# Decode attention score products: all cached key pages multiplied on GpSimd through three product buffers, with a separate product buffer for the new key on the Vector engine

A Trainium2 kernel in raw Bass, reviewed for correctness before it was run.

## The reference

~~~python
import math
import jax, jax.numpy as jnp
from jax import lax
import numpy as np
D_MODEL = 1024
BATCH = 1
SEQ = 512
DEPTH = 2
DEC_BATCH = 8
DEC_SEQ = 1
PAST_LEN = 2048
PAGE_SIZE = 128
N_A_LAYERS = DEPTH // 2
N_B_LAYERS = DEPTH - N_A_LAYERS
H_A = 4
DK_A = D_MODEL // 2 // H_A
DV_A = D_MODEL // H_A
QK_A = H_A * DK_A
VW_A = H_A * DV_A
GATE_RANK = 16
GATE_TAU = 16.0
GLA_CHUNK = 32
IN_A = 2 * QK_A + 2 * VW_A + GATE_RANK
H_B = 8
DH_B = D_MODEL // (2 * H_B)
DV_B = 2 * DH_B
KW_B = H_B * 2 * DH_B
VW_B = H_B * DV_B
Q_BLOCK = 128
N_EXPERTS = 16
N_GROUPS = 4
EXPERTS_PER_GROUP = N_EXPERTS // N_GROUPS
TOP_K = 2
D_FF_EXPERT = D_MODEL // 2
DEEPNORM_ALPHA = (2.0 * DEPTH) ** 0.25
DEEPNORM_BETA = (8.0 * DEPTH) ** -0.25
LN_EPS = 1e-5
RMS_EPS = 1e-6
NEG_BIG = -1e30
kernel_name = 'yoco_gla_diffattn_grouped_moe_step'
def layer_norm(x, g, b):
    xf = x.astype(jnp.float32)
    mu = jnp.mean(xf, axis=-1, keepdims=True)
    var = jnp.mean(jnp.square(xf - mu), axis=-1, keepdims=True)
    y = (xf - mu) * lax.rsqrt(var + LN_EPS) * g.astype(jnp.float32) + b.astype(jnp.float32)
    return y.astype(x.dtype)
def rms_norm(x, g):
    xf = x.astype(jnp.float32)
    y = xf * lax.rsqrt(jnp.mean(jnp.square(xf), axis=-1, keepdims=True) + RMS_EPS) * g.astype(jnp.float32)
    return y.astype(x.dtype)
def modulate(x, shift, scale):
    return x * (1.0 + scale[:, None, :]) + shift[:, None, :]
def alibi_slopes():
    return jnp.asarray([2.0 ** (-8.0 * (i + 1) / H_B) for i in range(H_B)], jnp.float32)
def gla_project(xm, w_in, w_gate_up, b_gate):
    n, t, _ = xm.shape
    p = xm @ w_in
    q, k, v, r, gd = jnp.split(p, [QK_A, 2 * QK_A, 2 * QK_A + VW_A, 2 * QK_A + 2 * VW_A], axis=-1)
    g = jax.nn.log_sigmoid(gd @ w_gate_up + b_gate) / GATE_TAU
    heads = lambda a: a.reshape(n, t, H_A, -1).transpose(0, 2, 1, 3)
    return heads(q) * (DK_A ** -0.5), heads(k), heads(v), heads(g), r.reshape(n, t, H_A, DV_A)
def gla_chunked(q, k, v, g, s0):
    b_, h_, t_, _ = q.shape
    nc = t_ // GLA_CHUNK
    to_chunks = lambda a: a.reshape(b_, h_, nc, GLA_CHUNK, a.shape[-1]).transpose(2, 0, 1, 3, 4)
    causal = jnp.tril(jnp.ones((GLA_CHUNK, GLA_CHUNK), bool))[:, :, None]
    def step(s, xs):
        qc, kc, vc, gc = xs
        cum = jnp.cumsum(gc, axis=2)
        inter = jnp.einsum('bhtk,bhkv->bhtv', qc * jnp.exp(cum), s)
        diff = cum[:, :, :, None, :] - cum[:, :, None, :, :]
        decay = jnp.exp(jnp.where(causal, diff, -jnp.inf))
        attn = jnp.einsum('bhtk,bhsk,bhtsk->bhts', qc, kc, decay)
        intra = jnp.einsum('bhts,bhsv->bhtv', attn, vc)
        last = cum[:, :, -1:, :]
        s_new = jnp.exp(last[:, :, 0])[..., None] * s + jnp.einsum('bhsk,bhsv->bhkv', kc * jnp.exp(last - cum), vc)
        return s_new, inter + intra
    s_fin, o = lax.scan(step, s0, (to_chunks(q), to_chunks(k), to_chunks(v), to_chunks(g)))
    o = o.transpose(1, 2, 0, 3, 4).reshape(b_, h_, t_, DV_A)
    return o, s_fin
def gla_recurrent(q, k, v, g, s0):
    def step(s, xs):
        qt, kt, vt, gt = xs
        s = jnp.exp(gt)[..., None] * s + kt[..., None] * vt[..., None, :]
        return s, jnp.einsum('bhk,bhkv->bhv', qt, s)
    mv = lambda a: jnp.moveaxis(a, 2, 0)
    s_fin, o = lax.scan(step, s0, (mv(q), mv(k), mv(v), mv(g)))
    return o.transpose(1, 2, 0, 3), s_fin
def gla_output(o, r, gn, w_o):
    n, _, t, _ = o.shape
    o = rms_norm(o.transpose(0, 2, 1, 3), gn) * jax.nn.silu(r)
    return o.reshape(n, t, VW_A) @ w_o
def diff_lambda(lq1, lk1, lq2, lk2, lam_init):
    f = lambda a: a.astype(jnp.float32)
    return jnp.exp(jnp.sum(f(lq1) * f(lk1))) - jnp.exp(jnp.sum(f(lq2) * f(lk2))) + lam_init
def diff_attn_prompt(q, k, v, lam):
    b_, t_ = q.shape[:2]
    nb = t_ // Q_BLOCK
    slopes = alibi_slopes()
    kf = k.astype(jnp.float32)
    k1, k2 = kf[..., :DH_B], kf[..., DH_B:]
    vf = v.astype(jnp.float32)
    kpos = jnp.arange(t_)
    qb = q.reshape(b_, nb, Q_BLOCK, H_B, 2 * DH_B).transpose(1, 0, 2, 3, 4)
    def block(xs):
        qblk, i = xs
        qf = qblk.astype(jnp.float32)
        qpos = i * Q_BLOCK + jnp.arange(Q_BLOCK)
        dist = (qpos[:, None] - kpos[None, :]).astype(jnp.float32)
        bias = jnp.where(dist >= 0, -slopes[:, None, None] * dist, -jnp.inf)
        p1 = jax.nn.softmax(jnp.einsum('bqhd,bkhd->bhqk', qf[..., :DH_B], k1) + bias, axis=-1)
        p2 = jax.nn.softmax(jnp.einsum('bqhd,bkhd->bhqk', qf[..., DH_B:], k2) + bias, axis=-1)
        return jnp.einsum('bhqk,bkhv->bqhv', p1 - lam * p2, vf)
    o = lax.map(block, (qb, jnp.arange(nb)))
    return o.transpose(1, 0, 2, 3, 4).reshape(b_, t_, H_B, DV_B)
def diff_attn_sample(q, k_new, v_new, cache_k, cache_v, page_table, lam):
    db, s_ = q.shape[:2]
    n_pages = page_table.shape[1]
    slopes = alibi_slopes()
    qf = q.astype(jnp.float32)
    q1, q2 = qf[..., :DH_B], qf[..., DH_B:]
    qpos = PAST_LEN + jnp.arange(s_)
    def online(m, l, a, s, vf):
        m_new = jnp.maximum(m, jnp.max(s, axis=-1))
        corr = jnp.exp(m - m_new)
        p = jnp.exp(s - m_new[..., None])
        return m_new, l * corr + jnp.sum(p, axis=-1), a * corr[..., None] + jnp.einsum('bhqk,bkhv->bhqv', p, vf)
    def update(carry, k, v, bias):
        m1, l1, a1, m2, l2, a2 = carry
        kf, vf = k.astype(jnp.float32), v.astype(jnp.float32)
        s1 = jnp.einsum('bqhd,bkhd->bhqk', q1, kf[..., :DH_B]) + bias
        s2 = jnp.einsum('bqhd,bkhd->bhqk', q2, kf[..., DH_B:]) + bias
        m1, l1, a1 = online(m1, l1, a1, s1, vf)
        m2, l2, a2 = online(m2, l2, a2, s2, vf)
        return (m1, l1, a1, m2, l2, a2)
    def page_step(carry, xs):
        phys, j = xs
        kpos = j * PAGE_SIZE + jnp.arange(PAGE_SIZE)
        dist = (qpos[:, None] - kpos[None, :]).astype(jnp.float32)
        bias = -slopes[:, None, None] * dist
        return update(carry, cache_k[phys], cache_v[phys], bias), None
    m0 = jnp.full((db, H_B, s_), NEG_BIG, jnp.float32)
    l0 = jnp.zeros((db, H_B, s_), jnp.float32)
    a0 = jnp.zeros((db, H_B, s_, DV_B), jnp.float32)
    carry, _ = lax.scan(page_step, (m0, l0, a0, m0, l0, a0), (page_table.T, jnp.arange(n_pages)))
    dist = (qpos[:, None] - qpos[None, :]).astype(jnp.float32)
    bias = jnp.where(dist >= 0, -slopes[:, None, None] * dist, -jnp.inf)
    m1, l1, a1, m2, l2, a2 = update(carry, k_new, v_new, bias)
    o = a1 / l1[..., None] - lam * (a2 / l2[..., None])
    return o.transpose(0, 2, 1, 3)
def diff_output(o, subln, lam_init, w_o):
    n, t = o.shape[:2]
    o = rms_norm(o, subln) * (1.0 - lam_init)
    return o.reshape(n, t, VW_B).astype(w_o.dtype) @ w_o
def shared_kv(x, c, w_ada_kv, b_ada_kv, w_kv):
    n, t, _ = x.shape
    sh, sc = jnp.split(c @ w_ada_kv + b_ada_kv, 2, axis=-1)
    kv = modulate(x, sh, sc) @ w_kv
    return kv[..., :KW_B].reshape(n, t, H_B, 2 * DH_B), kv[..., KW_B:].reshape(n, t, H_B, DV_B)
def moe_ffn(xm, w_router, b_router, w_gate, w_up, w_down):
    shp = xm.shape
    xt = xm.reshape(-1, D_MODEL)
    probs = jax.nn.softmax((xt @ w_router + b_router).astype(jnp.float32), axis=-1)
    pg = probs.reshape(-1, N_GROUPS, EXPERTS_PER_GROUP)
    gscore = jnp.sum(lax.top_k(pg, TOP_K)[0], axis=-1)
    gidx = jnp.argmax(gscore, axis=-1)
    in_group = jnp.take_along_axis(pg, gidx[:, None, None], axis=1)[:, 0]
    vals, idx = lax.top_k(in_group, TOP_K)
    wts = vals / jnp.sum(vals, axis=-1, keepdims=True)
    eidx = gidx[:, None] * EXPERTS_PER_GROUP + idx
    comb = jnp.sum(jax.nn.one_hot(eidx, N_EXPERTS, dtype=jnp.float32) * wts[..., None], axis=1).astype(xt.dtype)
    y = jnp.zeros_like(xt)
    for e in range(N_EXPERTS):
        h = jax.nn.silu(xt @ w_gate[e]) * (xt @ w_up[e])
        y = y + comb[:, e:e + 1] * (h @ w_down[e])
    return y.reshape(shp)
def setup_inputs(seed: int = 0) -> dict:
    key = jax.random.key(seed)
    ks = iter(jax.random.split(key, 48))
    nrm = lambda shape, scale: scale * jax.random.normal(next(ks), shape, jnp.float32)
    n_pages = PAST_LEN // PAGE_SIZE
    n_pool = (DEC_BATCH * n_pages * 5) // 4
    d_s = D_MODEL ** -0.5
    beta = DEEPNORM_BETA
    col_a = jnp.concatenate([jnp.ones((2 * QK_A,)), jnp.full((VW_A,), beta), jnp.ones((VW_A + GATE_RANK,))])
    col_kv = jnp.concatenate([jnp.ones((KW_B,)), jnp.full((VW_B,), beta)])
    perm = jax.random.permutation(next(ks), n_pool)[:DEC_BATCH * n_pages]
    return {
        'x_prompt': nrm((BATCH, SEQ, D_MODEL), 1.0),
        'x_sample': nrm((DEC_BATCH, DEC_SEQ, D_MODEL), 1.0),
        'c_prompt': nrm((BATCH, D_MODEL), 1.0),
        'c_sample': nrm((DEC_BATCH, D_MODEL), 1.0),
        'state_gla': nrm((N_A_LAYERS, DEC_BATCH, H_A, DK_A, DV_A), 0.5),
        'cache_k': nrm((n_pool, PAGE_SIZE, H_B, 2 * DH_B), 1.0),
        'cache_v': nrm((n_pool, PAGE_SIZE, H_B, DV_B), 1.0),
        'page_table': perm.reshape(DEC_BATCH, n_pages).astype(jnp.int32),
        'w_ada': nrm((DEPTH, D_MODEL, 6 * D_MODEL), 0.5 * d_s),
        'b_ada': nrm((DEPTH, 6 * D_MODEL), 0.02),
        'ln_mix_g': 1.0 + nrm((DEPTH, D_MODEL), 0.02),
        'ln_mix_b': nrm((DEPTH, D_MODEL), 0.02),
        'ln_ffn_g': 1.0 + nrm((DEPTH, D_MODEL), 0.02),
        'ln_ffn_b': nrm((DEPTH, D_MODEL), 0.02),
        'w_in_a': nrm((N_A_LAYERS, D_MODEL, IN_A), d_s) * col_a,
        'w_gate_up_a': nrm((N_A_LAYERS, GATE_RANK, QK_A), GATE_RANK ** -0.5),
        'b_gate_a': nrm((N_A_LAYERS, QK_A), 0.5),
        'gn_a': 1.0 + nrm((N_A_LAYERS, DV_A), 0.02),
        'w_o_a': nrm((N_A_LAYERS, VW_A, D_MODEL), beta * VW_A ** -0.5),
        'w_ada_kv': nrm((D_MODEL, 2 * D_MODEL), 0.5 * d_s),
        'b_ada_kv': nrm((2 * D_MODEL,), 0.02),
        'w_kv': nrm((D_MODEL, KW_B + VW_B), d_s) * col_kv,
        'w_q_b': nrm((N_B_LAYERS, D_MODEL, KW_B), d_s),
        'lam_q1': nrm((N_B_LAYERS, DH_B), 0.1),
        'lam_k1': nrm((N_B_LAYERS, DH_B), 0.1),
        'lam_q2': nrm((N_B_LAYERS, DH_B), 0.1),
        'lam_k2': nrm((N_B_LAYERS, DH_B), 0.1),
        'subln_b': 1.0 + nrm((N_B_LAYERS, DV_B), 0.02),
        'w_o_b': nrm((N_B_LAYERS, VW_B, D_MODEL), beta * VW_B ** -0.5),
        'w_router': nrm((D_MODEL, N_EXPERTS), d_s),
        'b_router': nrm((N_EXPERTS,), 0.01),
        'w_exp_gate': nrm((DEPTH, N_EXPERTS, D_MODEL, D_FF_EXPERT), d_s),
        'w_exp_up': nrm((DEPTH, N_EXPERTS, D_MODEL, D_FF_EXPERT), beta * d_s),
        'w_exp_down': nrm((DEPTH, N_EXPERTS, D_FF_EXPERT, D_MODEL), beta * D_FF_EXPERT ** -0.5),
    }
def reference(x_prompt, x_sample, c_prompt, c_sample, state_gla, cache_k, cache_v, page_table,
              w_ada, b_ada, ln_mix_g, ln_mix_b, ln_ffn_g, ln_ffn_b,
              w_in_a, w_gate_up_a, b_gate_a, gn_a, w_o_a,
              w_ada_kv, b_ada_kv, w_kv,
              w_q_b, lam_q1, lam_k1, lam_q2, lam_k2, subln_b, w_o_b,
              w_router, b_router, w_exp_gate, w_exp_up, w_exp_down):
    def run(x, c, prompt):
        n, t, _ = x.shape
        gla_states = []
        k_sh = None
        v_sh = None
        for l in range(DEPTH):
            sh1, sc1, g1, sh2, sc2, g2 = jnp.split(c @ w_ada[l] + b_ada[l], 6, axis=-1)
            xm = modulate(x, sh1, sc1)
            if l < N_A_LAYERS:
                q, k, v, g, r = gla_project(xm, w_in_a[l], w_gate_up_a[l], b_gate_a[l])
                if prompt:
                    s0 = jnp.zeros((n, H_A, DK_A, DV_A), x.dtype)
                    o, s_fin = gla_chunked(q, k, v, g, s0)
                else:
                    o, s_fin = gla_recurrent(q, k, v, g, state_gla[l])
                gla_states.append(s_fin)
                mix = gla_output(o, r, gn_a[l], w_o_a[l])
            else:
                lb = l - N_A_LAYERS
                lam_init = 0.8 - 0.6 * math.exp(-0.3 * l)
                lam = diff_lambda(lam_q1[lb], lam_k1[lb], lam_q2[lb], lam_k2[lb], lam_init)
                q = (xm @ w_q_b[lb]).reshape(n, t, H_B, 2 * DH_B) * (DH_B ** -0.5)
                if prompt:
                    o = diff_attn_prompt(q, k_sh, v_sh, lam)
                else:
                    o = diff_attn_sample(q, k_sh, v_sh, cache_k, cache_v, page_table, lam)
                mix = diff_output(o, subln_b[lb], lam_init, w_o_b[lb]).astype(x.dtype)
            x = layer_norm(DEEPNORM_ALPHA * x + g1[:, None, :] * mix, ln_mix_g[l], ln_mix_b[l])
            xm = modulate(x, sh2, sc2)
            ff = moe_ffn(xm, w_router, b_router, w_exp_gate[l], w_exp_up[l], w_exp_down[l])
            x = layer_norm(DEEPNORM_ALPHA * x + g2[:, None, :] * ff, ln_ffn_g[l], ln_ffn_b[l])
            if l == N_A_LAYERS - 1:
                k_sh, v_sh = shared_kv(x, c, w_ada_kv, b_ada_kv, w_kv)
        return x, jnp.stack(gla_states), k_sh, v_sh
    y_prompt, s_prompt, k_prompt, v_prompt = run(x_prompt, c_prompt, True)
    y_sample, s_sample, k_sample, v_sample = run(x_sample, c_sample, False)
    bp, tp = x_prompt.shape[:2]
    k_prompt_pages = k_prompt.reshape(bp, tp // PAGE_SIZE, PAGE_SIZE, H_B, 2 * DH_B)
    v_prompt_pages = v_prompt.reshape(bp, tp // PAGE_SIZE, PAGE_SIZE, H_B, DV_B)
    return (y_prompt, y_sample, s_prompt, s_sample, k_prompt_pages, v_prompt_pages, k_sample, v_sample)
_drawn_inputs = setup_inputs
def setup_inputs(seed=0):
    import zlib
    import numpy as np
    out = dict(_drawn_inputs(seed))
    spreads = {}
    factors = {'gn_a': 8.0,
     'lam_q1': 5.151,
     'lam_k1': 3.691,
     'lam_q2': 3.549,
     'lam_k2': 8.0,
     'subln_b': 87.381,
     'b_router': 8.0}
    for name, (base, spread) in spreads.items():
        noise = np.random.default_rng([zlib.crc32(name.encode()), seed]).standard_normal(out[name].shape)
        drawn = base * np.exp(spread * noise) if base else spread * noise
        out[name] = __import__('jax').numpy.asarray(drawn.astype(out[name].dtype))
    for name, factor in factors.items():
        out[name] = (out[name] * factor).astype(out[name].dtype)
    return out
~~~

## The kernel before

This version passed the check below.

Parts that the change does not touch are left out, as marked.

~~~python
import math
from contextlib import ExitStack, nullcontext
import numpy as np
import concourse.bass as bass
from concourse import mybir
F32 = mybir.dt.float32
I32 = mybir.dt.int32
ALU = mybir.AluOpType
ACT = mybir.ActivationFunctionType
AX = mybir.AxisListType
P = 128
D = 1024
KT = D // P
SEQ, NS = 512, 8
TOK = SEQ + NS
TILES = [(i, P) for i in range(SEQ // P)] + [(SEQ // P, NS)]
NTT = len(TILES)
PAST, PAGE = 2048, 128
PAGES = PAST // PAGE
HA, DKA, DVA, CH = 4, 128, 256, 32
HB, DHB, DVB = 8, 64, 128
NE, NG, EPG, FF = 16, 4, 4, 512
DEPTH = 2
ALPHA = (2.0 * DEPTH) ** 0.25
LN_EPS, RMS_EPS, NEG = 1e-5, 1e-6, -1e30
LAM_INIT = 0.8 - 0.6 * math.exp(-0.3 * 1)
TAU = 16.0
SLOT_TILES = (2 * TOK + NE * (P - 1)) // P
SLOTS = SLOT_TILES * P
MIN_PAIRS = (-(-2 * TOK // P) + 1) // 2
LAST = SLOT_TILES + 1
NVEC = 6 * DEPTH + 2
held = []
def m_semaphore(nc, name):
    s = nc.alloc_semaphore(name=name)
# ... lines 36 to 46 left out
def allocate(nc, ctx):
    m = Mem()
    def sb(name, shape, dt=F32):
        return ctx.enter_context(nc.sbuf_tensor(name, shape, dt))
# ... lines 51 to 68 left out
    m.ps = [ctx.enter_context(nc.psum_tensor(f"ps{i}", [P, 512], F32)) for i in range(8)]
    m.psd = lambda n: m.ps[n]
    m.modD = nc.dram_tensor("mod_rows", (NVEC, NS + 1, D), F32).ap()
    m.xmD = nc.dram_tensor("xm_rows", (TOK, D), F32).ap()
    m.yD = nc.dram_tensor("y_rows", (SLOTS, D), F32).ap()
    m.qsD = nc.dram_tensor("q_sample_rows", (NS, D), F32).ap()
    m.newD = [nc.dram_tensor(f"new_{n}_rows", (NS, D), F32).ap() for n in ("k", "v")]
    m.osD = nc.dram_tensor("o_sample_rows", (NS, D), F32).ap()
# ... lines 77 to 88 left out
def first_chunks(nc, ctx, m, name, src):
    m.wr = [view(m.W, u * 4096, KT, 512) for u in range(2)]
    return [(m.wr[c], src.rearrange("(p k) n -> p k n", k=KT)[:, :, c * 512:(c + 1) * 512],
             ctx.enter_context(m_semaphore(nc, f"{name}_w_in{c}"))) for c in range(2)]
def stage_constants(nc, ctx, m):
    s_z = ctx.enter_context(m_semaphore(nc, "const_filled"))
    s_id = ctx.enter_context(m_semaphore(nc, "ident_ok"))
# ... lines 96 to 117 left out
def stage_ada(nc, ctx, m, a):
    sem = lambda n: ctx.enter_context(m_semaphore(nc, n))
# ... lines 120 to 234 left out
def modulation_rows(sp, m, vec, v0, v1, done):
    sp.dma_start(m.mod[0:NS, 1, v0:v1, :], m.modD[vec + v0:vec + v1, 0:NS, :].rearrange("v b n -> b v n")).then_inc(done, 16)
    sp.dma_start(m.mod[:, 0, v0:v1, :], m.modD[vec + v0:vec + v1, NS, :].partition_broadcast(P)).then_inc(done, 16)
def stage_modulate(nc, ctx, m, name, vec, nvec, have=0, load_x=None, keep_rows=False, ahead=()):
    sem = lambda n: ctx.enter_context(m_semaphore(nc, f"{name}_{n}"))
# ... lines 240 to 242 left out
    with nc.Block() as block:
# ... lines 244 to 263 left out
        def _(v):
# ... lines 265 to 268 left out
            for i, r in TILES:
                kind = i // (NTT - 1)
                if i >= 2:
                    v.wait_ge(tr, i - 1)
                    if keep_rows:
                        v.wait_ge(rows_out[i % 2], 16 * (i // 2))
                nc.vector.scalar_tensor_tensor(out=xm[i % 2][0:r, :], in0=m.mod[0:r, kind, 1, :], scalar=1.0,
                                               in1=m.x[0:r, i, :], op0=ALU.add, op1=ALU.mult)
                v.drain()
                nc.vector.tensor_tensor(xm[i % 2][0:r, :], xm[i % 2][0:r, :], m.mod[0:r, kind, 0, :], ALU.add).then_inc(xm_ok, 1)
        @block.tensor
        def _(pe):
# ... lines 281 to 297 left out
def stage_gla_project(nc, ctx, m, a, ahead):
    sem = lambda n: ctx.enter_context(m_semaphore(nc, f"glap_{n}"))
# ... lines 300 to 315 left out
    with nc.Block() as block:
        @block.sync
        def _(sp):
            for c in range(6):
                if c >= 2:
                    if c - 2 < 2:
                        sp.wait_ge(qk_mm, HA * (c - 1))
                    else:
                        sp.wait_ge(vr_mm, (NTT - 1) * (c - 3))
                    sp.dma_start(m.wr[c % 2], w_src[:, :, c * 512:(c + 1) * 512]).then_inc(w_in[c % 2], 16)
                if c == 1:
                    sp.dma_start(wgd, w_src[:, :, 3072:3088]).then_inc(g_in, 16)
                    sp.dma_start(wgu, a["w_gate_up_a"][0]).then_inc(g_in, 16)
                    with nc.allow_non_contiguous_dma(reason="512 gate offsets, one per partition and head"):
                        sp.dma_start(bg, a["b_gate_a"][0].rearrange("(h p) -> p h", p=P)).then_inc(g_in, 16)
        @block.tensor
        def _(pe):
# ... lines 333 to 358 left out
            for c in range(4):
# ... lines 360 to 362 left out
                for i in range(NTT - 1):
                    n = c * (NTT - 1) + i
                    wait(pe, *((v_ev, n - 3) if n - 4 < 2 * (NTT - 1) else (r_ev, n - 3 - 2 * (NTT - 1))))
                    for k in range(KT):
                        last = nc.tensor.matmul(m.ps[4 + n % 4][:, :], m.xt[:, k, i * P:(i + 1) * P],
# ... lines 368 to 373 left out
        def _(s):
            for n in range(2 * HA):
                s.wait_ge(qk_mm, n + 1)
                dst = (m.q, m.k)[n // HA]
                scale = DKA ** -0.5 if n < HA else 1.0
                nc.scalar.activation(dst[:, n % HA, 0:SEQ], m.ps[n % 2][:, :], ACT.Copy, scale=scale)
                nc.scalar.activation(dst[:, n % HA, SEQ:TOK], m.ps[2 + n % 2][:, 0:NS], ACT.Copy,
# ... lines 381 to 420 left out
def stage_gla_prompt(nc, ctx, m, a):
    sem = lambda n: ctx.enter_context(m_semaphore(nc, f"gla_{n}"))
# ... lines 423 to 426 left out
    NCH = P // CH
    off = [HA * TOK]
    def take(*shape):
        v = view(m.R, off[0], *shape)
        off[0] += int(np.prod(shape))
        return v
    cum = take(HA, P)
# ... lines 434 to 439 left out
    S = [view(m.W, u * D, HA, DVA) for u in range(2)]
# ... lines 441 to 446 left out
    with nc.Block() as block:
# ... lines 448 to 460 left out
        def _(v):
            v.wait_ge(mask_ok, 1 + NCH)
            def body(i, first):
                tok = bass.ds(i * P, P)
                if not first:
                    v.wait_ge(exp_ok, i)
                for h in range(HA):
# ... lines 468 to 474 left out
                v.wait_ge(exp_ok, i + 1)
                if not first:
                    v.wait_ge(o_mm, NCH * i)
                nc.vector.tensor_tensor(kl, m.k[:, :, tok], elast, ALU.mult)
# ... lines 479 to 502 left out
        def _(s):
            def body(i, first):
                if not first:
                    s.wait_ge(o_mm, NCH * i)
                nc.scalar.copy(vs.rearrange("p h n -> p (h n)"), m.v[:, bass.ds(i, 1), :].rearrange("p a n -> p (a n)")).then_inc(v_ok, 1)
                s.wait_ge(dif_ok, i + 1)
                if not first:
                    s.wait_ge(fac_ok, i)
                    s.wait_ge(s_ok, HA * NCH * i)
# ... lines 512 to 522 left out
        def _(pe):
# ... lines 524 to 529 left out
            def body(i, first):
# ... lines 531 to 542 left out
                pe.wait_ge(at_ok, i + 1)
                if not first:
                    pe.wait_ge(o_ev, i)
                    pe.wait_ge(s_ok, HA * NCH * i)
# ... lines 547 to 573 left out
def stage_gla_sample(nc, ctx, m, a):
    sem = lambda n: ctx.enter_context(m_semaphore(nc, f"glas_{n}"))
# ... lines 576 to 646 left out
def stage_mix_output(nc, ctx, m, name, groups, gain, gate_r, factor, w_o, next_vec):
    sem = lambda n: ctx.enter_context(m_semaphore(nc, f"{name}_{n}"))
# ... lines 649 to 659 left out
    with nc.Block() as block:
# ... lines 661 to 671 left out
        def _(s):
# ... lines 673 to 679 left out
            s.wait_ge(eps_ok, 1)
            for n, (i, r) in enumerate(order):
                s.wait_ge(sq_ok, n + 1)
                nc.scalar.activation(ss[0:r, i, :], ss[0:r, i, :], ACT.Sqrt, scale=1.0 / width, bias=m.small[0:r, 500:501]).then_inc(sd_ok, 1)
# ... lines 684 to 697 left out
        def _(v):
# ... lines 699 to 710 left out
            squares(0)
            for n, (i, r) in enumerate(order):
                if n + 1 < NTT:
                    squares(n + 1)
# ... lines 715 to 723 left out
                last.then_inc(row_ok, 1)
            for n, (i, r) in enumerate(order):
                v.wait_ge(mm, n + 1)
                banks = (6, 7) if n == 0 else (4, 5) if n % 2 else (6, 7)
                ln.mixed(v, i, r, [m.ps[b] for b in banks]).then_inc(ev, 1)
                ln.stats(v, i, r)
# ... lines 730 to 733 left out
        def _(pe):
# ... lines 735 to 743 left out
            def project(n):
# ... lines 745 to 747 left out
                for c in range(2):
                    for k in range(KT):
                        last = nc.tensor.matmul(m.ps[(4 if n % 2 else 6) + c][0:r, :], m.xt[:, k, i * P:i * P + r],
                                                w[:, k, c * 512:(c + 1) * 512], start=(k == 0), stop=(k == KT - 1))
                last.then_inc(mm, 1)
# ... lines 753 to 768 left out
class LayerNorm:
    def __init__(self, nc, ctx, m, name):
        sem = lambda n: ctx.enter_context(m_semaphore(nc, f"{name}_ln_{n}"))
# ... lines 772 to 775 left out
    def mixed(self, v, i, r, halves):
        nc, m = self.nc, self.m
        for n in range(2):
            c = slice(n * 512, (n + 1) * 512)
            last = nc.vector.tensor_tensor(m.R[0:r, 6 * D + n * 512:6 * D + (n + 1) * 512], halves[n][0:r, :],
                                           m.mod[0:r, i // (NTT - 1), 2, c], ALU.mult)
        return last
    def stats(self, v, i, r):
# ... lines 784 to 816 left out
def expert_weights(nc, ctx, m, l, a):
    return [(n, [view(m.W, (2 * j + u) * 4096, k, 4096 // k) for u in range(2)], a[f"w_exp_{n}"][l],
             [ctx.enter_context(m_semaphore(nc, f"moe{l}_{n}_in{u}")) for u in range(2)], k)
            for j, (n, k) in enumerate((("gate", KT), ("up", KT), ("down", FF // P)))]
def load_expert(sp, m, weights, tile, u, free=None):
    e = sp.value_load(m.texp[0:1, tile], min_val=0, max_val=NE - 1)
    for name, buf, source, loaded, k in weights:
        if free is not None:
            sp.wait_ge(*free[name])
        sp.dma_start(buf[u].rearrange("p k n -> p (k n)"),
                     source[bass.ds(e, 1)].rearrange("a (p k) n -> p (a k n)", k=k)).then_inc(loaded[u], 16)
def stage_route(nc, ctx, m, l, a, weights):
    sem = lambda n: ctx.enter_context(m_semaphore(nc, f"route{l}_{n}"))
# ... lines 830 to 833 left out
    def take(*shape):
        v = view(m.R, off[0], *shape)
        off[0] += int(np.prod(shape))
        return v
    wr, br = take(KT, 32), take(1, NE)[:, 0, :]
# ... lines 839 to 841 left out
    GS, GM = take(NTT, NG), take(NTT, NG)
# ... lines 843 to 853 left out
    NJ = 2 * NTT
# ... lines 855 to 858 left out
    with nc.Block() as block:
# ... lines 860 to 919 left out
        def _(v):
            V = nc.vector
# ... lines 922 to 925 left out
            def bc(x):
                return x.unsqueeze(2).to_broadcast([P, NTT, x.shape[-1] if False else NE])
            V.memset(wr[:, :, NE:32], 0.0).then_inc(wz_ok, 1)
            V.memset(L, 0.0)
# ... lines 930 to 949 left out
            pairs = [(x, y) for x in range(EPG) for y in range(x + 1, EPG)]
            for n, (x, y) in enumerate(pairs):
                tt(G3 if n else GS, e4[:, :, :, x], e4[:, :, :, y], ALU.add)
                if n:
                    tt(GS, GS, G3, ALU.max)
# ... lines 955 to 1023 left out
            V.tensor_scalar(m.texp[0:1, SLOT_TILES:SLOT_TILES + 1], tmp16[0:1, 0:1], float(-MIN_PAIRS), None, ALU.add).then_inc(te_ok, 1)
            for c, O in enumerate((O1, O2)):
                tt(O, O, RK, ALU.mult)
                V.tensor_reduce(out=slot[:, c, :], in_=O, axis=AX.X, op=ALU.add)
# ... lines 1028 to 1042 left out
def stage_experts(nc, ctx, m, l, weights):
    sem = lambda n: ctx.enter_context(m_semaphore(nc, f"moe{l}_{n}"))
# ... lines 1045 to 1047 left out
    NT = SLOT_TILES
    FT = FF // P
# ... lines 1050 to 1070 left out
    with nc.Block() as block:
        @block.sync
        def _(sp):
            def step(i, u, t):
                if t == 0:
                    sp.wait_ge(x_in[0], 16)
                    load_expert(sp, m, weights[2:3], slice(0, 1), 0)
                elif t == 1:
                    load_expert(sp, m, weights, slice(1, 2), 1)
                else:
                    load_expert(sp, m, weights, bass.ds(2 * i + u, 1), u,
                                {"gate": (gu_mm, 4 * i + (2 * u - 2)), "up": (gu_mm, 4 * i + (2 * u - 2)),
# ... lines 1083 to 1097 left out
        def _(pe):
            def x_transpose(i, u, first):
                pe.wait_ge(x_in[u], 16 * i + 16)
                if not first:
                    pe.wait_ge(x_cp, 2 * i + u)
                for k in range(KT):
# ... lines 1104 to 1121 left out
            def down(u, n, wd_value, full):
# ... lines 1123 to 1126 left out
                def product(a):
                    for k in range(FT):
                        for c in range(2):
                            at = 64 * (a if c == 0 else 1 - a)
                            last = nc.tensor.matmul(psy[c][at:at + 64, :], ht[u][:, k, 64 * (1 - a):64 * (2 - a)],
                                                    wd[u][:, k, c * 512:(c + 1) * 512],
# ... lines 1133 to 1201 left out
        def _(v):
            V = nc.vector
# ... lines 1204 to 1220 left out
def stage_combine(nc, ctx, m, l, stores=None, next_vec=None):
    sem = lambda n: ctx.enter_context(m_semaphore(nc, f"comb{l}_{n}"))
# ... lines 1223 to 1227 left out
    with nc.Block() as block:
# ... lines 1229 to 1268 left out
        def _(sp):
            if next_vec is not None:
                modulation_rows(sp, m, next_vec, 0, 2, mod_in)
                sp.wait_ge(mod_in, 32)
            if stores is not None:
                for i, r in TILES:
                    sp.wait_ge(ln.done, i + 1)
                    dst = (stores[0].rearrange("b t n -> (b t) n")[i * P:(i + 1) * P, :] if i < NTT - 1
                           else stores[1].rearrange("b s n -> (b s) n"))
                    sp.dma_start(dst, m.x[0:r, i, :]).then_inc(out, 16)
                sp.wait_ge(out, 16 * NTT)
def stage_ln_rows(nc, ctx, m, name, g, b):
    s_in = ctx.enter_context(m_semaphore(nc, f"{name}_in"))
# ... lines 1282 to 1287 left out
def stage_shared_kv(nc, ctx, m, a, ahead, next_vec):
    sem = lambda n: ctx.enter_context(m_semaphore(nc, f"kv_{n}"))
# ... lines 1290 to 1296 left out
    with nc.Block() as block:
        @block.sync
        def _(sp):
            modulation_rows(sp, m, next_vec, 0, 3, mod_in)
            for c in range(2, 4):
                sp.wait_ge(mm, (NTT - 1) * (c - 1))
                sp.dma_start(m.wr[c % 2], w_src[:, :, c * 512:(c + 1) * 512]).then_inc(w_in[c % 2], 16)
            for j, (t, name) in enumerate(((m.kk, "k"), (m.vv, "v"))):
                sp.wait_ge(ev, 2 * (NTT - 1) * (j + 1))
                sp.wait_ge(sm_ev, 2 * (j + 1))
# ... lines 1307 to 1344 left out
def stage_queries(nc, ctx, m, a, ahead):
    sem = lambda n: ctx.enter_context(m_semaphore(nc, f"q_{n}"))
# ... lines 1347 to 1353 left out
    C, CP, GRP, NP = 2 * HB, 32, 4, PAGES + 1
    m.sample_at = 23552
    nd = m.W[:, m.sample_at + 580:m.sample_at + 580 + PAGES]
    m.bt = view(m.W, m.sample_at + NP * C, NP, C)
    m.lw = view(m.W, m.sample_at + 600, GRP, CP)
    m.vn, m.bmask = m.mod[:, 0, 0, :], m.mod[:, 0, 1, :]
    m.pt = m.small[0:1, 128:128 + NS * PAGES].bitcast(I32)
    t0, t1, pt_in = sem("t0"), sem("t1"), sem("pt_in")
    m.coef = m.small[:, 33:34]
# ... lines 1363 to 1371 left out
    with nc.Block() as block:
        @block.sync
        def _(sp):
            for n, name in enumerate(("lam_q1", "lam_q2", "lam_k1", "lam_k2")):
                sp.dma_start(lrow[:, n * DHB:(n + 1) * DHB], a[name]).then_inc(l_in, 16)
            sp.dma_start(m.pt, a["page_table"].rearrange("b j -> (b j)").unsqueeze(0)).then_inc(pt_in, 16)
# ... lines 1378 to 1382 left out
        def _(g):
# ... lines 1384 to 1394 left out
            G = nc.gpsimd
            G.memset(m.vn, 0.0)
            G.memset(m.lw, 1.0)
            G.memset(m.bmask, 1.0).then_inc(t0, 1)
            G.iota(nd, pattern=[[P, PAGES]], base=-PAST, channel_multiplier=1, allow_small_or_imprecise_dtypes=True).then_inc(t0, 1)
            G.memset(m.bt[:, PAGES:NP, :], 0.0).then_inc(t0, 1)
            g.wait_ge(t0, 3)
            G.affine_select(out=m.bt[:, PAGES:NP, :], in_=m.bt[:, PAGES:NP, :], compare_op=ALU.is_ge, fill=NEG, base=0,
                            pattern=[[0, 1], [0, C]], channel_multiplier=-1).then_inc(t1, 1)
            for n in range(GRP):
# ... lines 1405 to 1440 left out
        def _(v):
            v.wait_ge(t0, 3)
            for h in range(HB):
                nc.vector.tensor_scalar(m.bt[:, 0:PAGES, 2 * h:2 * h + 2], nd.unsqueeze(2).to_broadcast([P, PAGES, 2]),
                                        2.0 ** (-8.0 * (h + 1) / HB), None, ALU.mult)
            for c in range(2):
# ... lines 1447 to 1467 left out
def stage_attention(nc, ctx, m, a):
    sem = lambda n: ctx.enter_context(m_semaphore(nc, f"at_{n}"))
    kr_ok, k_tr, kt_ok, sc_mm, sb_ok, nb_ok, p_ok, c_ok, c_tr, c_cp, o_mm, o_ev = (sem(n) for n in
        ("kr_ok", "k_tr", "kt_ok", "sc_mm", "sb_ok", "nb_ok", "p_ok", "c_ok", "c_tr", "c_cp", "o_mm", "o_ev"))
    RING, GRP = 8, 4
    VG = PAGES // 2
    k_in = [sem(f"k_in{u}") for u in range(RING)]
    v_in = [sem(f"v_in{u}") for u in range(2)]
    q_in, kn_in, vn_in, o_out, os_in, z_ok = (sem(n) for n in
        ("q_in", "kn_in", "vn_in", "o_out", "os_in", "z_ok"))
    dp_ok, pp_ok = sem("dp_ok"), sem("pp_ok")
    ks_ok, mx_ok, mx_tr, mr_ok, mb_mm, sh_ok, e_ok, l_ok, l_mm, l_ev, pv_mm, om_ok, or_mm, or_ev = (sem(n) for n in
        ("ks_ok", "mx_ok", "mx_tr", "mr_ok", "mb_mm", "sh_ok", "e_ok", "l_ok", "l_mm", "l_ev", "pv_mm", "om_ok",
         "or_mm", "or_ev"))
    NQ = SEQ // P
    C, CP = 2 * HB, 32
    NP = PAGES + 1
    base = 4608
    khr = view(m.R, base, NQ, P)
    qh = m.R[:, base + 512:base + 1024]
    kth = m.R[:, base + 1024:base + 1536]
    SP = [[m.R[:, base + 2080 + 512 * (2 * u + j):base + 2080 + 512 * (2 * u + j + 1)] for j in range(2)] for u in range(2)]
    ct = [m.R[:, base + 4128 + 512 * u:base + 4128 + 512 * (u + 1)] for u in range(2)]
    mx = [m.small[:, 40 + 2 * u:42 + 2 * u] for u in range(2)]
    ls = [m.small[:, 44 + 2 * u:46 + 2 * u] for u in range(2)]
    r1 = [m.small[:, 48 + i:49 + i] for i in range(NQ)]
    lm = m.small[:, 52:53]
    kp = [m.W[:, u * D:(u + 1) * D] for u in range(4)] + [m.lnr[:, 0, :], m.lnr[:, 1, :],
                                                        m.kk[:, NTT - 1, :], m.vv[:, NTT - 1, :]]
    vp = [m.W[:, (4 + u) * D:(5 + u) * D] for u in range(4)]
    xtf = m.xt[:, :, :].rearrange("p k t -> p (k t)")
    qb, kn = xtf[:, 0:D], xtf[:, D:2 * D]
    v_prod, g_prod = xtf[:, 2 * D:3 * D], [xtf[:, 3 * D:4 * D], m.v[:, NTT - 1, :]]
    g_pages = [j for j in range(PAGES) if j % 4]
    NV, NPOOL = NP - len(g_pages), len(g_pages)
    vn, bmask, om = m.vn, m.bmask, m.mod[:, 1, 0, :]
    orow = m.mod[0:1, 1, 1, :]
    o1 = m.sample_at
    S, BT, lw = view(m.W, o1, NP, C), m.bt, m.lw
    m1 = m.W[:, o1 + 2 * NP * C:o1 + 2 * NP * C + C]
    mr = m.W[0:C, o1 + 560:o1 + 561]
    cf = m.W[:, o1 + 561:o1 + 562]
    dg = m.W[0:C, o1 + 562:o1 + 562 + C]
    lsum = m.W[:, o1 + 730:o1 + 730 + C]
    PR = view(m.R, base + 1536, NP, CP)
    pt = m.pt
    ks = a["cache_k"].rearrange("g p h d -> g p (h d)")
    vs = a["cache_v"].rearrange("g p h d -> g p (h d)")
    KT_B, SC_B, CT_B, O_B, PSO, MISC = m.ps[0], [m.ps[1], m.ps[2]], m.ps[3], m.ps[4], [m.ps[5], m.ps[6]], m.ps[7]
    def seqs(eng, body):
        body(0)
        body(1)
        with eng.Fori(2, NS - 1) as b:
            body(b)
        body(NS - 1)
    with nc.Block() as block:
        @block.sync
        def _(sp):
            def load_values(b, p):
                if isinstance(b, int) and b < 0:
                    return
                last_seq = isinstance(b, int) and b == NS - 1
                in_key_ring = last_seq and 2 <= p < 2 + RING // 2
                pages = [sp.value_load(pt[0:1, bass.ds(b * PAGES + 2 * p + g, 1)], min_val=0, max_val=ks.shape[0] - 1)
                         for g in range(2)]
                if last_seq and p >= 2 + RING // 2:
                    sp.wait_ge(pv_mm, VG * b + p % 2 + 1)
                elif not in_key_ring and not (isinstance(b, int) and VG * b + p < 2):
                    sp.wait_ge(pv_mm, VG * b + p - 1)
                for g, page in enumerate(pages):
                    buf, loaded = vp[2 * (p % 2) + g], v_in[p % 2]
                    if in_key_ring:
                        n = 2 * p - 4 + g
                        buf, loaded = kp[n], k_in[n]
                        sp.wait_ge(ks_ok, NP * b + PAGES - RING + n + 1)
                    sp.dma_start(buf, vs[bass.ds(page, 1)].rearrange("g p n -> p (g n)")).then_inc(loaded, 16)
                if p == (6 if last_seq else 2):
                    sp.dma_start(vn[0:1, :], m.newD[1][bass.ds(b, 1), :]).then_inc(vn_in, 16)
            LAG = 5
            def body(b):
                first = isinstance(b, int) and b == 0
                for j in range(PAGES):
                    page = sp.value_load(pt[0:1, bass.ds(b * PAGES + j, 1)], min_val=0, max_val=ks.shape[0] - 1)
                    if j >= RING:
                        wait(sp, ks_ok, NP * b + j - RING + 1)
                    elif not first:
                        sp.wait_ge(ks_ok, NP * b + (j - RING))
                    if j == (0 if first else RING - 1):
                        sp.dma_start(qb, m.qsD[bass.ds(b, 1), :].to_broadcast([P, D])).then_inc(q_in, 16)
                        if first:
                            sp.wait_ge(z_ok, 2)
                        sp.dma_start(kn[0:1, :], m.newD[0][bass.ds(b, 1), :]).then_inc(kn_in, 16)
                    sp.dma_start(kp[j % RING], ks[bass.ds(page, 1)].rearrange("g p n -> p (g n)")).then_inc(k_in[j % RING], 16)
                    if j % 2:
                        p = (j - LAG) // 2
                        load_values(b - 1 if p >= 0 else b - 2, p % VG)
            seqs(sp, body)
            for p in range(VG - (LAG - 1) // 2, 2 * VG):
                load_values(NS - 2 + p // VG, p % VG)
            sp.wait_ge(o_out, 16 * NS)
            sp.dma_start(m.v[0:NS, NTT - 1, :], m.osD).then_inc(os_in, 16)
            sp.wait_ge(os_in, 16)
        @block.gpsimd
        def _(g):
            G = nc.gpsimd
            G.memset(kn, 0.0).then_inc(z_ok, 1)
            G.memset(PR, 0.0).then_inc(z_ok, 1)
            def body(b):
                g.wait_ge(q_in, 16 * b + 16)
                for n, j in enumerate(g_pages):
                    g.wait_ge(k_in[j % RING], 16 * (PAGES // RING) * b + 16 * (j // RING + 1))
                    wait(g, ks_ok, NP * b + (g_pages[n - 2] + 1 - (NP if n < 2 else 0)))
                    G.tensor_tensor(g_prod[n % 2], kp[j % RING], qb, ALU.mult).then_inc(pp_ok, 1)
            seqs(g, body)
        @block.tensor
        def _(pe):
            def k_transpose(h):
                pe.wait_ge(kr_ok, h + 1)
                wait(pe, kt_ok, h)
                for j in range(NQ):
                    last = nc.tensor.transpose(KT_B[:, j * P:(j + 1) * P], khr[:, j, :], m.ident[:, :])
                last.then_inc(k_tr, 1)
            def finish(u, i, h):
                pe.wait_ge(c_ok, u + 1)
                wait(pe, c_cp, u)
                for j in range(i + 1):
                    last = nc.tensor.transpose(CT_B[:, j * P:(j + 1) * P], SP[i % 2][0][:, j * P:(j + 1) * P], m.ident[:, :])
                last.then_inc(c_tr, 1)
                pe.wait_ge(c_cp, u + 1)
                wait(pe, o_ev, u)
                for j in range(i + 1):
                    last = nc.tensor.matmul(O_B[:, (i % 2) * DVB:(i % 2 + 1) * DVB], ct[i % 2][:, j * P:(j + 1) * P],
                                            m.vv[:, j, bass.ds(h * DVB, DVB)], start=(j == 0), stop=(j == i))
                last.then_inc(o_mm, 1)
            def values(b, p):
                half = p % 2
                if p == 0:
                    pe.wait_ge(e_ok, b + 1)
                    wait(pe, om_ok, b)
                bufs = vp[2 * half:2 * half + 2]
                if isinstance(b, int) and b == NS - 1 and 2 <= p < 2 + RING // 2:
                    bufs = kp[2 * p - 4:2 * p - 2]
                    for n in (2 * p - 4, 2 * p - 3):
                        pe.wait_ge(k_in[n], 16 * (PAGES // RING) * NS + 16)
                elif isinstance(b, int) and b == NS - 1 and p >= 2:
                    pe.wait_ge(v_in[half], 32 * (VG // 2 * b + 2))
                else:
                    pe.wait_ge(v_in[half], 32 * (VG // 2 * b + p // 2 + 1))
                for n in range(2):
                    c = slice(n * 512, (n + 1) * 512)
                    for j in (2 * p, 2 * p + 1):
                        g = j % GRP
                        last = nc.tensor.matmul(PSO[n][g * CP:(g + 1) * CP, :], PR[:, j, :], bufs[j % 2][:, c],
                                                start=(j < GRP), stop=(j >= PAGES - GRP and g > 0), tile_position=(0, g * CP))
                if p == VG - 1:
                    pe.wait_ge(vn_in, 16 * b + 16)
                    for n in range(2):
                        last = nc.tensor.matmul(PSO[n][0:CP, :], PR[:, PAGES, :], vn[:, n * 512:(n + 1) * 512],
                                                start=False, stop=True, tile_position=(0, 0))
                last.then_inc(pv_mm, 1)
# ... lines 1628 to 1640 left out
            def body(b):
                st = isinstance(b, int)
                for i in range(NQ):
                    u = NQ * b + i
                    if i == 0:
                        pe.wait_ge(kt_ok, b + 1)
                    wait(pe, sb_ok, 2 * u)
                    if i == 2 and not (st and b < 2):
                        pe.wait_ge(or_ev, b - 1)
                    for j in range(2):
# ... lines 1651 to 1653 left out
                    last.then_inc(sc_mm, 1)
                    if i == 2 and not (st and b == HB - 1):
                        k_transpose(b + 1)
                    if not (st and b == 0):
                        values(b - 1, 2 * i)
                    if i:
                        finish(u - 1, i - 1, b)
                    if not (st and b == 0):
                        values(b - 1, 2 * i + 1)
                    if i == 1 and not (st and b < 2):
                        row(b - 2, u + 1)
                softmax(b)
# ... lines 1666 to 1674 left out
        def _(s):
# ... lines 1676 to 1696 left out
            def body(b):
                st = isinstance(b, int)
                for i in range(NQ):
                    u = NQ * b + i
# ... lines 1701 to 1706 left out
                    last.then_inc(p_ok, 1)
                    if i == 1 and not (st and b == HB - 1):
                        stage(b + 1)
                    if i == NQ - 1 and not (st and b == HB - 1):
                        q_copy(b + 1)
                        k_copy(b + 1)
                    if i == 1 and not (st and b < 2):
                        row_out(b - 2)
                s.wait_ge(sh_ok, b + 1)
# ... lines 1716 to 1725 left out
        @block.vector
        def _(v):
            V = nc.vector
            def weigh(u, i):
                v.wait_ge(p_ok, u + 1)
                p1, p2 = (SP[i % 2][j][:, 0:(i + 1) * P] for j in range(2))
                V.reciprocal(r1[i], ls[i % 2][:, 1:2])
                V.tensor_scalar(lm, ls[i % 2][:, 0:1], m.lam, -1.0, ALU.mult, ALU.mult)
                v.drain()
                V.tensor_tensor(lm, lm, r1[i], ALU.mult)
                v.drain()
                V.reciprocal(r1[i], ls[i % 2][:, 0:1])
                V.scalar_tensor_tensor(out=p1, in0=p2, scalar=lm, in1=p1, op0=ALU.mult, op1=ALU.add).then_inc(c_ok, 1)
            def keep(u, i, h):
                v.wait_ge(o_mm, u + 1)
                V.tensor_scalar(m.v[:, i, bass.ds(h * DVB, DVB)], O_B[:, (i % 2) * DVB:(i % 2 + 1) * DVB], r1[i], None,
                                ALU.mult).then_inc(o_ev, 1)
            def unit(b, i):
                st = isinstance(b, int)
                u, w = NQ * b + i, (i + 1) * P
                v.wait_ge(sc_mm, u + 1)
                wait(v, c_tr, u - 1)
                for j in range(2):
                    V.scalar_tensor_tensor(out=SP[i % 2][j][:, 0:w], in0=m.dist[:, SEQ - w:SEQ], scalar=m.slope[:, bass.ds(b, 1)],
                                           in1=SC_B[j][:, 0:w], op0=ALU.mult, op1=ALU.add).then_inc(sb_ok, 1)
                v.drain()
                for j in range(2):
                    V.tensor_reduce(out=mx[i % 2][:, j:j + 1], in_=SP[i % 2][j][:, 0:w], axis=AX.X, op=ALU.max)
                v.drain()
                V.tensor_scalar(mx[i % 2], mx[i % 2], -1.0, None, ALU.mult).then_inc(nb_ok, 1)
            def multiply(b, j):
                if j < PAGES:
                    v.wait_ge(k_in[j % RING], 16 * (PAGES // RING) * b + 16 * (j // RING + 1))
                if j:
                    v.wait_ge(ks_ok, NP * b + j - 3)
                V.tensor_tensor(v_prod, kp[j % RING] if j < PAGES else kn, qb, ALU.mult).then_inc(dp_ok, 1)
            def sum_page(b, j):
                if j % 4:
                    n = g_pages.index(j)
                    v.wait_ge(pp_ok, NPOOL * b + n + 1)
                    prod = g_prod[n % 2]
                else:
                    v.wait_ge(dp_ok, NV * b + j // 4 + 1)
                    prod = v_prod
                V.tensor_reduce(out=S[:, j, :], in_=prod.rearrange("p (c d) -> p c d", d=DHB),
                                axis=AX.X, op=ALU.add).then_inc(ks_ok, 1)
            def fold(b):
                v.wait_ge(pv_mm, VG * (b + 1))
                wait(v, or_mm, b)
                for n in range(2):
                    c = slice(n * 512, (n + 1) * 512)
                    last = V.scalar_tensor_tensor(out=om[:, c], in0=PSO[n][:, :], scalar=cf, in1=bmask[:, c], op0=ALU.mult, op1=ALU.mult)
                last.then_inc(om_ok, 1)
            def body(b):
                st = isinstance(b, int)
                v.wait_ge(q_in, 16 * b + 16)
                v.wait_ge(kn_in, 16 * b + 16)
                multiply(b, 0)
                for i in range(NQ):
                    sum_page(b, 4 * i)
                    sum_page(b, 4 * i + 1)
                    if i:
                        weigh(NQ * b + i - 1, i - 1)
                    if i > 1:
                        keep(NQ * b + i - 2, i - 2, b)
                    elif i == 1 and not (st and b == 0):
                        keep(NQ * b - 1, NQ - 1, b - 1)
                    sum_page(b, 4 * i + 2)
                    multiply(b, 4 * i + 4)
                    sum_page(b, 4 * i + 3)
                    unit(b, i)
                sum_page(b, PAGES)
                v.drain()
                V.tensor_tensor(S, S, BT, ALU.add)
                v.drain()
                V.tensor_reduce(out=m1, in_=S.rearrange("p j c -> p c j"), axis=AX.X, op=ALU.max).then_inc(mx_ok, 1)
                weigh(NQ * b + NQ - 1, NQ - 1)
                v.wait_ge(mx_tr, b + 1)
                V.tensor_reduce(out=mr, in_=MISC[0:C, 0:P], axis=AX.X, op=ALU.max)
                v.drain()
                V.tensor_scalar(dg, m.ident[0:C, 0:C], mr, None, ALU.mult).then_inc(mr_ok, 1)
                keep(NQ * b + NQ - 2, NQ - 2, b)
                v.wait_ge(mb_mm, b + 1)
                V.tensor_tensor(S, S, MISC[:, P:P + C].unsqueeze(1).to_broadcast([P, NP, C]), ALU.subtract).then_inc(sh_ok, 1)
                if not (st and b == 0):
                    fold(b - 1)
                v.wait_ge(e_ok, b + 1)
                V.tensor_reduce(out=lsum, in_=PR[:, :, 0:C].rearrange("p j c -> p c j"), axis=AX.X, op=ALU.add)
                v.drain()
                V.tensor_copy(lw[:, :, 0:C], lsum.unsqueeze(1).to_broadcast([P, GRP, C])).then_inc(l_ok, 1)
                v.wait_ge(l_mm, b + 1)
                V.reciprocal(cf, MISC[:, 160:161])
                v.drain()
                V.tensor_tensor(cf, cf, m.coef, ALU.mult)
                v.drain()
            seqs(v, body)
            keep(HB * NQ - 1, NQ - 1, HB - 1)
            fold(NS - 1)
            v.drain()
            V.memset(m.xt[:, :, TOK:SEQ + 32], 0.0)
OUTS = [("y_prompt", (1, SEQ, D)), ("y_sample", (NS, 1, D)), ("s_prompt", (1, 1, HA, DKA, DVA)),
# ... lines 1827 to 1863 left out
def kernel(**inputs):
# ... lines 1865 to 1870 left out
    for name, value in inputs.items():
        x = _np.ascontiguousarray(value)
        arrays[f"in_{name}_dram"] = x
        a[name] = nc.dram_tensor(f"in_{name}_dram", x.shape, _mybir.dt.from_np(x.dtype), kind="ExternalInput").ap()
    for name, shape in OUTS:
        a[name] = nc.dram_tensor(f"out_{name}_dram", shape, F32, kind="ExternalOutput").ap()
# ... lines 1877 to 1880 left out
~~~

## The change

The change moves every cached-page product `kp * qb` in `stage_attention` to GpSimd, so that the Vector engine only sums those products. GpSimd rotates through three product buffers guarded by `ks_ok`. The Vector engine keeps one multiply per sequence, the new key row, issued at the start of the trip into its own buffer `n_prod` and summed last. With the page products off the Vector engine, its queue should be shorter.

~~~diff
--- before.py
+++ after.py
@@ -1496,11 +1496,11 @@
                                                         m.kk[:, NTT - 1, :], m.vv[:, NTT - 1, :]]
     vp = [m.W[:, (4 + u) * D:(5 + u) * D] for u in range(4)]
     xtf = m.xt[:, :, :].rearrange("p k t -> p (k t)")
     qb, kn = xtf[:, 0:D], xtf[:, D:2 * D]
-    v_prod, g_prod = xtf[:, 2 * D:3 * D], [xtf[:, 3 * D:4 * D], m.v[:, NTT - 1, :]]
-    g_pages = [j for j in range(PAGES) if j % 4]
-    NV, NPOOL = NP - len(g_pages), len(g_pages)
+    n_prod = m.mod[:, 0, 2, :]
+    g_prod = [xtf[:, 2 * D:3 * D], xtf[:, 3 * D:4 * D], m.v[:, NTT - 1, :]]
+    NBUF = len(g_prod)
     vn, bmask, om = m.vn, m.bmask, m.mod[:, 1, 0, :]
     orow = m.mod[0:1, 1, 1, :]
     o1 = m.sample_at
     S, BT, lw = view(m.W, o1, NP, C), m.bt, m.lw
@@ -1573,12 +1573,15 @@
             G.memset(kn, 0.0).then_inc(z_ok, 1)
             G.memset(PR, 0.0).then_inc(z_ok, 1)
             def body(b):
                 g.wait_ge(q_in, 16 * b + 16)
-                for n, j in enumerate(g_pages):
+                for j in range(PAGES):
                     g.wait_ge(k_in[j % RING], 16 * (PAGES // RING) * b + 16 * (j // RING + 1))
-                    wait(g, ks_ok, NP * b + (g_pages[n - 2] + 1 - (NP if n < 2 else 0)))
-                    G.tensor_tensor(g_prod[n % 2], kp[j % RING], qb, ALU.mult).then_inc(pp_ok, 1)
+                    if j >= NBUF:
+                        g.wait_ge(ks_ok, NP * b + j - NBUF + 1)
+                    elif not (isinstance(b, int) and b == 0):
+                        g.wait_ge(ks_ok, NP * (b - 1) + PAGES - NBUF + j + 1)
+                    G.tensor_tensor(g_prod[j % NBUF], kp[j % RING], qb, ALU.mult).then_inc(pp_ok, 1)
             seqs(g, body)
         @block.tensor
         def _(pe):
             def k_transpose(h):
@@ -1752,22 +1755,19 @@
                 for j in range(2):
                     V.tensor_reduce(out=mx[i % 2][:, j:j + 1], in_=SP[i % 2][j][:, 0:w], axis=AX.X, op=ALU.max)
                 v.drain()
                 V.tensor_scalar(mx[i % 2], mx[i % 2], -1.0, None, ALU.mult).then_inc(nb_ok, 1)
-            def multiply(b, j):
+            def multiply_new(b):
+                if not (isinstance(b, int) and b == 0):
+                    v.wait_ge(ks_ok, NP * b)
+                V.tensor_tensor(n_prod, kn, qb, ALU.mult).then_inc(dp_ok, 1)
+            def sum_page(b, j):
                 if j < PAGES:
-                    v.wait_ge(k_in[j % RING], 16 * (PAGES // RING) * b + 16 * (j // RING + 1))
-                if j:
-                    v.wait_ge(ks_ok, NP * b + j - 3)
-                V.tensor_tensor(v_prod, kp[j % RING] if j < PAGES else kn, qb, ALU.mult).then_inc(dp_ok, 1)
-            def sum_page(b, j):
-                if j % 4:
-                    n = g_pages.index(j)
-                    v.wait_ge(pp_ok, NPOOL * b + n + 1)
-                    prod = g_prod[n % 2]
+                    v.wait_ge(pp_ok, PAGES * b + j + 1)
+                    prod = g_prod[j % NBUF]
                 else:
-                    v.wait_ge(dp_ok, NV * b + j // 4 + 1)
-                    prod = v_prod
+                    v.wait_ge(dp_ok, b + 1)
+                    prod = n_prod
                 V.tensor_reduce(out=S[:, j, :], in_=prod.rearrange("p (c d) -> p c d", d=DHB),
                                 axis=AX.X, op=ALU.add).then_inc(ks_ok, 1)
             def fold(b):
                 v.wait_ge(pv_mm, VG * (b + 1))
@@ -1779,9 +1779,9 @@
             def body(b):
                 st = isinstance(b, int)
                 v.wait_ge(q_in, 16 * b + 16)
                 v.wait_ge(kn_in, 16 * b + 16)
-                multiply(b, 0)
+                multiply_new(b)
                 for i in range(NQ):
                     sum_page(b, 4 * i)
                     sum_page(b, 4 * i + 1)
                     if i:
@@ -1790,9 +1790,8 @@
                         keep(NQ * b + i - 2, i - 2, b)
                     elif i == 1 and not (st and b == 0):
                         keep(NQ * b - 1, NQ - 1, b - 1)
                     sum_page(b, 4 * i + 2)
-                    multiply(b, 4 * i + 4)
                     sum_page(b, 4 * i + 3)
                     unit(b, i)
                 sum_page(b, PAGES)
                 v.drain()
~~~

## The check

The check is the build for the chip, then a run in the instruction-level simulator with its race detector on. The run must end, and the outputs must be finite and agree with the reference within bounds. The ways it can end:

A. it passes
B. a data race: two accesses to the same memory (SBUF, PSUM or DRAM) that nothing orders, a PSUM bank conflict among them
C. a semaphore race: a wait that different increments can meet, or an increment or clear that is not ordered with a wait and can change what the wait sees
D. deadlock or hang: instructions wait on each other for ever, whether the build finds the cycle, the simulator stops, or the run times out
E. NaN or inf turns up in an output or on the way
F. wrong values: finite, but they differ from the reference by more than the check allows
G. a read of memory that was never written or still holds another tile's data, or an access out of bounds
H. the build refuses the kernel: no space, an operand or instruction that the hardware rules do not allow, or a check of the builder such as low-precision accumulation
I. the chip stops the program with an error

## The review, before the run

**GpSimd ring inside one sequence.** Page j writes `g_prod[j % 3]` after `ks_ok >= 17b + j - 2`, so pages 0..j-3 are summed. `sum_page` waits `pp_ok >= 16b + j + 1`, and GpSimd adds exactly 16 per sequence. Safe.

**Ring across sequences.** This looked doubtful because 16 is not a multiple of 3.
- Buffer 0 is last used by page 15 of the previous sequence, so its reuse needs `17(b-1) + 16`. The explicit wait for j = 0 gives only `17(b-1) + 14`.
- The preceding `g.wait_ge(q_in, 16 * b + 16)` closes the gap. SP issues that `qb` load at j = 7, after `ks_ok >= 17b - 1 = 17(b-1) + 16`, which means page 15 has been summed.
- Buffer 1 (page 13) needs +14 and waits for +15. Buffer 2 (page 14) needs +15 and waits for +16.
- The order through SP and a DMA is the same kind that already orders the `kn` memset before the Vector read, through `z_ok` and `kn_in`. No race.

**Key pages.** A reload of `kp[j % RING]` waits for the sum of the page that used it. That sum waited for GpSimd's product, so the DMA cannot overtake the read. The last sequence's value pages in the key ring wait on `ks_ok` in the same way. Each `k_in[u]` has one load in flight.

**`qb` and `kn`.** The next load waits for the sum of page 15. `multiply_new` precedes that sum in the Vector queue, and every GpSimd use of `qb` is covered by `pp_ok`. Safe.

**`dp_ok`.** One increment per sequence against `b + 1`. `n_prod` is rewritten only after `ks_ok >= 17b`, which includes the sum of the new key. Safe.

**Deadlock.** GpSimd page j needs sum j-3, and sum j needs product j. SP needs sums eight pages back. The order of `ks_ok` increments on the Vector engine is unchanged, and it no longer waits on `k_in`. No cycle.

**End of stage.** `m.v[0:NS, NTT - 1, :]` is loaded after all `o_out`, so after every product in that buffer has been read. The final memset of `m.xt` follows all sums.

**The storage of `n_prod`.** This place deserves the least trust: `n_prod = m.mod[:, 0, 2, :]`.
- `stage_shared_kv` loads three vectors ahead with `modulation_rows(sp, m, next_vec, 0, 3, mod_in)`: shift, scale and gate of the next layer. For kind 0, `m.mod[:, 0, v0:v1, :]` is the prompt row broadcast to 128 partitions. Index 2 is therefore the prompt gate g1 of layer 1.
- Attention already borrows `m.mod[:, 0, 0]`, `[:, 0, 1]`, `[:, 1, 0]` and `[0:1, 1, 1]`, the shift and scale that are dead by then. It leaves index 2 alone for both kinds.
- The next mix output reads it: `LayerNorm.mixed` multiplies the projection by `m.mod[0:r, i // (NTT - 1), 2, c]`, and kind is 0 for all four prompt tiles.
- No visible line reloads it in between. A reload in the hidden lines of `stage_mix_output` would make the third vector in the shared-KV load pointless.

`kn` is zero except in row 0, so the eight `multiply_new` calls leave zeros in partitions 1..127 and a key-query product in partition 0. For 508 of 512 prompt tokens the attention branch is multiplied by zero. The other four tokens, one per tile, get a meaningless gate.

The true gate is about 0.5 in size, and `subln_b` is scaled by about 87. The lost branch outweighs `ALPHA * x`, so `y_prompt` moves far beyond any bound. The values stay finite. Blocks separate the writer and the reader, so this is no race. `y_sample` uses kind 1 and is intact, and the states and K/V outputs are computed earlier.

**Build.** `m.mod[..., 2, :]` is a valid 1024-wide fp32 slice and GpSimd touches no PSUM. The removed names have no visible remaining uses.

A 5%, B 3%, C 1%, D 2%, E 1%, F 86%, G 1%, H 1%, I 0%.

Forecast: F

## The result

The version gave wrong values.

~~~text
output 0 (1, 512, 1024): relative error 1.334e+00 (under 2e-2 is asked for); farthest at (0, 403, 872): -1.0468389987945557 for 9.662788391113281
output 1 (8, 1, 1024): relative error 3.742e-06 (under 2e-2 is asked for); farthest at (6, 0, 1018): -2.1684365272521973 for -2.1684067249298096
output 2 (1, 1, 4, 128, 256): relative error 2.296e-06 (under 2e-2 is asked for); farthest at (0, 0, 2, 65, 47): 18.66061782836914 for 18.660768508911133
output 3 (1, 8, 4, 128, 256): relative error 6.113e-07 (under 2e-2 is asked for); farthest at (0, 4, 3, 90, 108): -4.593504428863525 for -4.5935139656066895
output 4 (1, 4, 128, 8, 128): relative error 2.482e-06 (under 2e-2 is asked for); farthest at (0, 3, 95, 6, 88): -0.7714903950691223 for -0.771464467048645
output 5 (1, 4, 128, 8, 128): relative error 2.465e-06 (under 2e-2 is asked for); farthest at (0, 3, 95, 6, 85): 0.00679142028093338 for 0.006780505180358887
output 6 (8, 1, 8, 128): relative error 1.153e-06 (under 2e-2 is asked for); farthest at (0, 0, 7, 43): 2.377213954925537 for 2.3772199153900146
output 7 (8, 1, 8, 128): relative error 1.137e-06 (under 2e-2 is asked for); farthest at (0, 0, 3, 1): -0.3875512182712555 for -0.38755446672439575
~~~

## The repair

A later version passed the same check. Against the failing version:

~~~diff
--- before.py
+++ after.py
@@ -1491,20 +1491,20 @@
     mx = [m.small[:, 40 + 2 * u:42 + 2 * u] for u in range(2)]
     ls = [m.small[:, 44 + 2 * u:46 + 2 * u] for u in range(2)]
     r1 = [m.small[:, 48 + i:49 + i] for i in range(NQ)]
     lm = m.small[:, 52:53]
     kp = [m.W[:, u * D:(u + 1) * D] for u in range(4)] + [m.lnr[:, 0, :], m.lnr[:, 1, :],
                                                         m.kk[:, NTT - 1, :], m.vv[:, NTT - 1, :]]
     vp = [m.W[:, (4 + u) * D:(5 + u) * D] for u in range(4)]
     xtf = m.xt[:, :, :].rearrange("p k t -> p (k t)")
     qb, kn = xtf[:, 0:D], xtf[:, D:2 * D]
-    n_prod = m.mod[:, 0, 2, :]
-    g_prod = [xtf[:, 2 * D:3 * D], xtf[:, 3 * D:4 * D], m.v[:, NTT - 1, :]]
+    n_prod = xtf[:, 2 * D:3 * D]
+    g_prod = [xtf[:, 3 * D:4 * D], m.v[:, NTT - 1, :]]
     NBUF = len(g_prod)
     vn, bmask, om = m.vn, m.bmask, m.mod[:, 1, 0, :]
     orow = m.mod[0:1, 1, 1, :]
     o1 = m.sample_at
     S, BT, lw = view(m.W, o1, NP, C), m.bt, m.lw
     m1 = m.W[:, o1 + 2 * NP * C:o1 + 2 * NP * C + C]
     mr = m.W[0:C, o1 + 560:o1 + 561]
     cf = m.W[:, o1 + 561:o1 + 562]
     dg = m.W[0:C, o1 + 562:o1 + 562 + C]
~~~

## Why

The fault is the storage chosen for the new-key product: `n_prod = m.mod[:, 0, 2, :]`. Those bytes were still in use.

`stage_shared_kv` calls `modulation_rows(sp, m, next_vec, 0, 3, mod_in)`, which loads three vectors of the next layer's modulation. Its second DMA, `m.mod[:, 0, v0:v1, :]`, broadcasts the prompt rows to all partitions. By the split order `sh1, sc1, g1` in the reference, index 2 is g1, the gate of the second layer's attention branch. The reader is `LayerNorm.mixed`, which multiplies each projected half by `m.mod[0:r, i // (NTT - 1), 2, c]`. For the four prompt tiles, `i // (NTT - 1)` is 0.

The order of events is as follows.
1. The gate is loaded during the shared K/V stage.
2. In attention, `multiply_new` runs once per sequence and executes `V.tensor_tensor(n_prod, kn, qb, ALU.mult)`.
3. The mix output then reads index 2 as if it were still the gate.

`kn` is cleared by `G.memset(kn, 0.0)` and later filled only in `kn[0:1, :]`. The product is therefore zero in partitions 1 to 127 and a key-query product in partition 0. Prompt rows 0, 128, 256 and 384 receive a wrong gate, and the other 508 receive a gate of zero. The farthest element, row 403, lies in tile 3 at partition 19 (403 - 384), one of the zeroed ones.

The size fits too.
- The reference multiplies the normalised attention rows by `subln_b`, about 87, and by `1.0 - lam_init`, about 0.64. It projects with weights of scale `beta * VW_B ** -0.5`, where beta is 0.5.
- The branch is therefore about 28 in size, and about 14 after a gate of about 0.5. The residual `ALPHA * x` is about 1.4.
- Losing the branch leaves a nearly unrelated normalised row. Two unrelated rows of equal norm differ by about 1.41 in relative terms, and the tool printed 1.334e+00.

The other outputs confirm the place. Output 1 agrees to 3.742e-06: sample rows take `kind` 1, whose index 2 is untouched. Outputs 2 to 7 are the GLA states and the shared K/V rows, which are formed before attention.

In the repair, `n_prod = xtf[:, 2 * D:3 * D]` is the cure. That slice held `v_prod` in the version that passed, so it is already free during attention, and the gate survives. It costs one of the three GpSimd buffers, so `g_prod` shrinks to two and `NBUF` follows through `len(g_prod)`. The shrink only makes room. The three-buffer ring was not at fault, because every cached-page score passed through it and output 1 is right. This is a real cure, since the value that was overwritten now reaches its reader.

The repair changes both lines together, so no run isolates `n_prod` alone. The lines of `stage_mix_output` that might load modulation rows are left out above. The failing and passing runs together show that nothing there reloads index 2 in time.

## On a chip

The fault would do the same harm on a chip: the gate is overwritten and then read in properly ordered program steps, so the prompt output would be wrong with no error raised. This rests on the kernel's code alone, since neither timing nor any rule of the simulator is involved.

## The review in hindsight

The review was right in both cause and letter. The deciding step was to ask what the borrowed bytes held rather than only who synchronises on them: "Index 2 is therefore the prompt gate g1 of layer 1." It got there from the range `0, 3` in `modulation_rows(sp, m, next_vec, 0, 3, mod_in)` and from the index in `LayerNorm.mixed`. It also noticed that attention already borrowed indices 0 and 1 and left 2 alone.

The possible reload in hidden lines was handled soundly: it argued that a reload would make the third vector of the early load pointless, and the run agrees. It also predicted which outputs would stay intact, and outputs 1 to 7 match.

The ring of three buffers over 16 pages was worked out with numbers, including the gap that only `q_in` closes, and the correct sample output supports that finding.

## What to carry to other kernels

When a change places scratch data in a slice of a long-lived tensor, trace that slice back to its last load and forward to its next reader across stage boundaries, index by index. Neighbouring slices being free proves nothing: here indices 0 and 1 of `m.mod` were dead and index 2 was the gate still to be applied. Correct semaphores and a silent race detector do not help, because the overwrite is well ordered. An error confined to one output points first to data that the correct outputs' paths do not read, or read before the overwrite.
